# A change to a kernel

A Trainium2 kernel in raw Bass. Each change is traced through the code before it is run; then its result is given, and at the end why.

## The inputs

From the reference program:

~~~python
D_MODEL = 2048
BATCH = 1
SEQ = 256
DEPTH = 1
ATTN_WIDTH = D_MODEL // 2
ATTN_HEAD_DIM = 128
N_ATTN_HEADS = ATTN_WIDTH // ATTN_HEAD_DIM
SSM_WIDTH = D_MODEL - ATTN_WIDTH
SSM_HEAD_DIM = 64
N_SSM_HEADS = SSM_WIDTH // SSM_HEAD_DIM
N_SSM_GROUPS = 2
SSM_HEADS_PER_GROUP = N_SSM_HEADS // N_SSM_GROUPS
D_STATE = 128
SSM_CONV = 4
SSM_CHUNK = 256
SSM_CONV_CH = SSM_WIDTH + 2 * N_SSM_GROUPS * D_STATE
MOBA_BLOCK = 256
MOBA_TOPK = 3
MOBA_Q_CHUNK = 32
REL_BUCKETS = 32
REL_MAX_DIST = 128
FFN_DIM = 5632
FFN_CONV = 3
IN_COLS = 3 * ATTN_WIDTH + 2 * SSM_WIDTH + 2 * N_SSM_GROUPS * D_STATE + N_SSM_HEADS
EPS = 1e-6
D_MIX = D_MODEL
D_RWKV = D_MIX // 2
RWKV_HEAD = 64
RWKV_HEADS = D_RWKV // RWKV_HEAD
D_POOL = D_MIX - D_RWKV
POOL_WINDOWS = (2, 4, 8, 16)
N_POOL_GROUPS = len(POOL_WINDOWS)
POOL_GROUP = D_POOL // N_POOL_GROUPS
DECAY_LORA = max(32, int(round(1.8 * D_RWKV ** 0.5 / 32)) * 32)
AAA_LORA = max(32, int(round(1.8 * D_RWKV ** 0.5 / 32)) * 32)
def setup_inputs(seed=0):
    out = dict(first_inputs(seed))
    for name, value in second_inputs(seed + 1).items():
        if name != "x":
            out[name + "_2"] = value
    return out
def setup_inputs(seed=0):
    import zlib
    import numpy as np
    out = dict(_drawn_inputs(seed))
    spreads = {}
    factors = {'b_ada': 3.378,
     'norm_mix_g': 2.854,
     'attn_norm_g': 4.889,
     'conv_ssm_b': 8.0,
     'd_skip': 21.514,
     'ssm_norm_g': 4.38,
     'norm_ffn_g': 3.214,
     'conv_ffn_b': 8.0,
     'b_ada_2': 3.534,
     'w2_2': 2.808,
     'a0_2': 5.474,
     'ln_x_w_2': 5.15,
     'ln_x_b_2': 33.223,
     'pool_b_2': 21.428,
     'conv_b_2': 8.0,
     'pool_scale_2': 3.737,
     'norm2_g_2': 3.203}
    for name, (base, spread) in spreads.items():
        noise = np.random.default_rng([zlib.crc32(name.encode()), seed]).standard_normal(out[name].shape)
        drawn = base * np.exp(spread * noise) if base else spread * noise
        out[name] = jnp.asarray(drawn.astype(out[name].dtype))
    for name, factor in factors.items():
        out[name] = (out[name] * factor).astype(out[name].dtype)
    return out
~~~

## The kernel

This version passes the check below. Parts that the changes do not touch are left out, as marked.

~~~python
from contextlib import ExitStack
import numpy as np
import concourse.bass as bass
from concourse import mybir
F32 = mybir.dt.float32
F32R = mybir.dt.float32r
ALU = mybir.AluOpType
ACT = mybir.ActivationFunctionType
AX_X = mybir.AxisListType.X
P = 128
D = 2048
T = 256
KT = D // P
# ... lines 14 to 26 left out
LN_SHIFT = 20
LN2 = float(np.log(2.0))
ADA_FIRST = 32
# ... lines 30 to 41 stand in the diff
U_DN1B = U_UP1B + 4 * FFN_B
U_LORA = U_DN1B + 2 * FFN_B
U_POOL = U_LORA + LORA_TILES
# ... lines 45 to 47 left out
U_DN2A = U_UP2A + 4 * FFN_A
U_UP2B = U_DN2A + 2 * FFN_A
U_DN2B = U_UP2B + 4 * FFN_B
# ... lines 51 to 57 stand in the diff
MODS = 6 * KT
PARAMS = [("b_ada", 2 * MODS), ("mix_g", KT), ("ffn_g", KT), ("final_g", KT), ("mix_g2", KT), ("ffn_g2", KT),
          ("final_g2", KT), ("attn_g", HT), ("ssm_g", HT), ("ssm_cw", 48), ("ssm_cb", 12), ("d_skip", HT),
# ... lines 61 to 70 left out
CCOL, _n = {}, 0
for _name, _w in CONSTS:
    CCOL[_name] = _n
# ... lines 74 to 107 left out
class Steps:
    def __init__(self, eng, sem):
        self.eng, self.sem, self.off, self.k = eng, sem, 0, 0
    def add(self, ins):
        ins.then_inc(self.sem, 1)
        self.k += 1
    def settle(self):
        self.eng.wait_ge(self.sem, self.off + self.k)
    def link(self, ins):
        self.add(ins)
        self.settle()
def build_program(nc, a, out):
    with ExitStack() as ctx:
        def sem(name):
            return ctx.enter_context(nc.semaphore(name))
        def sb(stack, name, shape, dt=F32):
            return stack.enter_context(nc.sbuf_tensor(name, shape, dt))
        with ExitStack() as under:
            w_lo = sb(under, "w_lo", [P, 4, UNIT], F32R)
        w_raw = sb(ctx, "w_raw", [P, 4, UNIT])
# ... lines 128 to 134 stand in the diff
            pool_raw = sb(under, "pool_raw", [P, HT, T])
        x = sb(ctx, "x", [P, KT, T])
        h_hi = sb(ctx, "h_hi", [P, KT, T], F32R)
        h_lo = sb(ctx, "h_lo", [P, KT, T], F32R)
        par = sb(ctx, "par", [P, NPAR])
        mod = sb(ctx, "mod", [P, 2 * MODS])
        gain = sb(ctx, "gain", [P, KT])
        half_shift = sb(ctx, "half_shift", [P, 1])
        ident = sb(ctx, "ident", [P, P])
        ones = sb(ctx, "ones", [P, P])
        with ExitStack() as under:
            scan_m = sb(under, "scan_m", [P, T])
            lora_wa = sb(under, "lora_wa", [P, 2, P])
# ... lines 148 to 153 stand in the diff
            conv_y = sb(s, "conv_y", [P, 2, 4, T])
            silu_g = sb(s, "silu_g", [P, 2, T])
            prod = sb(s, "prod", [P, 2, T])
        with ExitStack() as s:
# ... lines 158 to 163 left out
            qk = sb(s, "qk", [P, 16, T])
# ... lines 165 to 168 left out
            with ExitStack() as t:
                bias = [sb(t, "bias", [P, 4, T]), bias_b]
# ... lines 171 to 183 left out
        with ExitStack() as s:
# ... lines 185 to 199 left out
            with ExitStack() as t:
# ... lines 201 to 206 left out
                tok = [sb(t, f"tok{i}", [P, 3, 2, P]) for i in range(2)]
# ... lines 208 to 215 left out
        scratch = nc.dram_tensor("bias_rows", [HEADS, 384], F32, kind="Internal")
        w_loaded = [sem(f"w_loaded{i}") for i in range(4)]
        ada_loaded = [sem(f"ada_loaded{i}") for i in range(2)]
        par_in, c_in, c2_in, x_in, relb_in = sem("par_in"), sem("c_in"), sem("c2_in"), sem("x_in"), sem("relb_in")
# ... lines 220 to 226 stand in the diff
        n_t, n_hi, n_lo = sem("n_t"), sem("n_hi"), sem("n_lo")
        x_ready = sem("x_normed")
        hid_tap, hid_silu, hid_prod, hid_hi_s, hid_lo_s = (
            sem("hid_tap"), sem("hid_silu"), sem("hid_prod"), sem("hid_hi_ready"), sem("hid_lo_ready"))
        down_evac = sem("down_evac")
        stored = sem("stored")
        con_in, wkv_con_in, pool_in = sem("con_in"), sem("wkv_con_in"), sem("pool_in")
        bias_built, bias_out, bias_in = sem("bias_built"), sem("bias_out"), [sem(f"bias_in{b}") for b in range(2)]
        lora_wa_in, lora_g_in, x_out = sem("lora_wa_in"), sem("lora_g_in"), sem("x_out")
        x_back = [sem(f"x_back{i}") for i in range(3)]
        def pcol(name, j=0, n=1, rows=P):
            return par[0:rows, PCOL[name] + j:PCOL[name] + j + n]
        def at(t3, j):
            return t3[:, bass.ds(j, 1), :].rearrange("p a t -> p (a t)")
        def col(t2, j):
            return t2[:, bass.ds(j, 1)]
        def pc(name, j):
            return par[:, bass.ds(PCOL[name] + j, 1)]
        made = {}
        def S(name):
            if name not in made:
                made[name] = sem(name)
            return made[name]
# ... lines 250 to 255 stand in the diff
            return ps[:, b, a0:a1]
        def chunk_runs(eng, c0, c1, e0, body):
            n = (c1 - c0) // 2
            if n >= 2:
                with eng.Fori(0, n) as i:
                    body(i * 2 + c0, (e0 + c0) % 2)
                    body(i * 2 + (c0 + 1), (e0 + c0 + 1) % 2)
                c0 += 2 * n
            for c in range(c0, c1):
                body(c, (e0 + c) % 2)
        def down_order(e_next):
            first = 8 * (e_next % 2)
# ... lines 268 to 270 left out
        def _(sp):
            def load_w(u, slot, first=False):
                if not first:
                    sp.wait_ge(units_used, u - 1)
                src = a["w_stream"][bass.ds(u, 1)].rearrange("a p n -> p (a n)")
                sp.dma_start(w_raw[:, slot], src).then_inc(w_loaded[slot], 16)
            def units(u0, u1):
                n = (u1 - u0) // 4
                if n >= 2:
                    with sp.Fori(0, n) as g:
                        for j in range(4):
                            load_w(4 * g + (u0 + j), (u0 + j) % 4)
# ... lines 283 to 309 stand in the diff
            for b in range(2):
                if b:
                    sp.wait_ge(n_lo, N_ATT)
                else:
                    sp.wait_ge(S("ssm_y"), 8)
                src = bass.AP(tensor=scratch, offset=b * 4 * 384, ap=[[1, P], [384, 4], [1, T]])
                sp.dma_start(bias[b][:], src).then_inc(bias_in[b], 16)
# ... lines 317 to 320 left out
            sp.dma_start(recip[:].rearrange("p a t -> p (a t)"), a["consts"][:, CCOL["recip"]:CCOL["recip"] + 1024]).then_inc(pool_in, 16)
            sp.dma_start(wcon[:], a["consts"][:, CCOL["head64"]:CCOL["tri"]]).then_inc(wkv_con_in, 16)
            def load_lora_wa(i):
                src = a["lora_wa"][2 * i:2 * i + 2].rearrange("a p n -> p a n")
                sp.dma_start(lora_wa[:], src).then_inc(lora_wa_in, 16)
            def load_lora_g(i):
                src = a["lora_g"][2 * i:2 * i + 2].rearrange("a p k n -> p a k n")
# ... lines 328 to 358 left out
        def ssm_head(pe, mm, h):
            pe.wait_ge(S("lm"), h + 1)
            j, rows = h // 2, slice(64 * (h % 2), 64 * (h % 2) + 64)
            if h % 2 == 0 and j >= 2:
                pe.wait_ge(S("ssm_y"), j - 1)
            xs = slice(64 * h, 64 * h + 64)
# ... lines 365 to 389 left out
        def wkv_pe(pe, mm, pair, i):
            head64 = wk_const("head64", P)
            both = groups(i)
            units = beside(i)
# ... lines 394 to 514 left out
            for s, g, b in both:
                pe.wait_ge(S("u"), of(i, 4, 3, s))
                for k, src, n in ((0, u_tok[s], 0), (1, tok[s][:, 2], 2)):
                    for t in range(2):
                        for h, p in enumerate(HALVES):
                            for e, rows in enumerate(HALVES):
                                last = mm(ps[rows, b + h, T + t * 64:T + t * 64 + 64], src[p, t, rows],
                                          mats[s][p, 2 * e + t, n, :], start=k == 0 and t == 0, stop=k == 1 and t == 1,
                                          skip_group_check=True)
# ... lines 524 to 544 left out
        def _(pe):
# ... lines 546 to 554 left out
            def three(o, hi, lo, r_hi, r_lo, first, last, **kw):
                mm(o, hi, r_hi, start=first, stop=False, **kw)
                mm(o, hi, r_lo, start=False, stop=False, **kw)
                return mm(o, lo, r_hi, start=False, stop=last, **kw)
            def chunk(u0, e0, n0, kind, n_all=UNITS, i0=0):
                def body(c, par_):
                    pe.wait_ge(act_evac, c + (e0 + 1))
                    pe.wait_ge(dve_evac, c + (e0 + 1))
                    for i in range(i0, 4):
                        pe.wait_ge(lo_ready, 4 * c + (u0 + i + 1))
                        pe.wait_ge(n_lo, min(n0 + (16 if kind == "tile" else 4 * i + 4), n_all))
                        w_h, w_l = w_hi[:, slot_of(i, u0) % 2], w_lo[:, slot_of(i, u0)]
# ... lines 567 to 589 left out
            def down(u0, hc0, e_next, n):
                pe.wait_ge(act_evac, e_next + 2)
                pe.wait_ge(dve_evac, e_next + 2)
                def body(b, first=False):
                    for i in range(4):
                        pe.wait_ge(hid_lo_s, 2 * b + (hc0 + i // 2 + 1))
                        pe.wait_ge(lo_ready, 4 * b + (u0 + i + 1))
                        w_h, w_l = w_hi[:, slot_of(i, u0) % 2], w_lo[:, slot_of(i, u0)]
                        for j in range(16):
                            w = slice(j * P, j * P + P)
                            o = ps[:, j // 2, (j % 2) * T:(j % 2) * T + T]
                            last = three(o, w_h[:, w], w_l[:, w], at(hid_hi, 4 * b + i),
                                         at(hid_lo, 4 * b + i), first and i == 0 and j % 2 == 0, False,
                                         skip_group_check=True)
# ... lines 604 to 610 left out
            def pair(u, n, k0, first, n0=None, ks=(0, 8)):
# ... lines 612 to 614 left out
                w_h, w_l = w_hi[:, u % 2], w_lo[:, u % 4]
# ... lines 616 to 622 left out
                if ks[1] == 8:
                    last.then_inc(units_used, 1)
            def lora_tile(i):
                u = U_LORA + i
                pe.wait_ge(lo_ready, u + 1)
                w_h, w_l = w_hi[:, u % 2], w_lo[:, u % 4]
                o = ps[:, (C_LORA + i // 2) % 2, (i % 2) * T:(i % 2) * T + T]
                for k in range(KT):
                    if i == 0:
                        pe.wait_ge(n_lo, N_H2 + k + 1)
                    w = slice(k * P, k * P + P)
                    last = three(o, w_h[:, w], w_l[:, w], h_hi[:, k], h_lo[:, k], k == 0, k == KT - 1)
# ... lines 635 to 643 stand in the diff
            for j in range(4):
                last = nc.tensor.transpose(ps[:, 0, 16 * j:16 * j + 16], dtcs[:, j // 2, (j % 2) * P:(j % 2) * P + P],
# ... lines 646 to 744 left out
        def wkv_act(act, A, hi_unit, evac, i):
            both = groups(i)
            units = [u[0] for u in beside(i)]
# ... lines 748 to 817 left out
            if i == 2:
                nc.scalar.copy(h_hi[:, 0:4], y_raw[:]).then_inc(n_hi, 4)
            for s, g, b in both:
                act.wait_ge(S("y_var"), g + 1)
                A(wtmp[s][:, 1], wtmp[s][:, 1], ACT.Ln).then_inc(S("y_ln"), 1)
            for s, g, b in both:
                act.wait_ge(S("y_ln"), g + 1)
                A(wtmp[s][:, 1], wtmp[s][:, 1], ACT.Exp, scale=-0.5).then_inc(S("y_rsqrt"), 1)
            if i >= 2:
                for s, g, b in both:
                    act.wait_ge(n_t, N_RWKV + g + 1)
                    nc.scalar.copy(h_hi[:, g], wtmp[s][:, 2]).then_inc(n_hi, 1)
        @block.scalar
        def _(act):
            A = nc.scalar.activation
            act.nop().then_inc(act_evac, 2)
            def hi(c, i, u0):
# ... lines 835 to 845 stand in the diff
                act.wait_ge(units_used, 4 * c + (u0 + 4 + 2))
            def stat(s, tiles, dst_free, down_done=None):
                act.wait_ge(n_lo, dst_free)
                for k, src in enumerate(tiles):
# ... lines 850 to 854 left out
                    A(tmp[:, q % 4], src, ACT.Square).then_inc(sq_ready, 1)
            def root(s):
                act.wait_ge(var_ready, s + 1)
                A(rstd[:, s % 2], rstd[:, s % 2], ACT.Sqrt).then_inc(root_ready, 1)
            def norm(n0, dst, shifts):
                for k in range(len(shifts)):
                    act.wait_ge(n_t, n0 + k + 1)
                    A(h_hi[:, dst + k], tmp[:, (n0 + k) % 4], ACT.Identity, bias=shifts[k]).then_inc(n_hi, 1)
            def stream(u0, e0, c0, c1, evac, u_next):
                hi(c0, 2, u0)
                hi(c0, 3, u0)
                def body(c, par_):
                    hi(c, 0, u0)
                    hi(c, 1, u0)
                    evac[0](c - 1, 1 - par_)
                    hi(c, 2, u0)
                    evac[1](c - 1, 1 - par_)
                    hi(c, 3, u0)
                    evac[2](c - 1, 1 - par_)
                chunk_runs(act, c0 + 1, c1, e0, body)
                hi(0, 0, u_next)
                for f in evac:
                    f(c1 - 1, (e0 + c1 - 1) % 2)
                hi(0, 1, u_next)
            def none(c, par_):
                pass
            xs = [x[:, k] for k in range(KT)]
            zero = [pcol("zero")] * KT
            act.wait_ge(c_in, 16)
# ... lines 884 to 892 stand in the diff
                    act.nop().then_inc(act_evac, 1)
                elif c < 4:
                    for i in range(4):
                        j = 4 * (c - 1) + i
# ... lines 897 to 918 stand in the diff
                hi(c, 2, U_IN1)
                in1_silu(c - 1, (c - 1) % 2)
                hi(c, 3, U_IN1)
                if c == 3:
                    act.wait_ge(S("dt_in"), 1)
                    A(sp_w[:, 1], sp_w[:, 1], ACT.Exp).then_inc(S("dt_exp"), 1)
# ... lines 925 to 931 stand in the diff
                A(lm[:, h % 4], lm[:, h % 4], ACT.Exp).then_inc(S("decay"), 1)
            for g in range(2):
                act.wait_ge(S("ssm_gated"), g + 1)
                stat(1 + g, [xbc[:, 4 * g + k] for k in range(4)], N_H1 + 16)
# ... lines 936 to 938 left out
            for b in range(2):
                act.wait_ge(S("logits"), b + 1)
                A(logit[b][:], logit[b][:], ACT.Exp).then_inc(S("exps"), 1)
            for b in range(2):
                act.wait_ge(S("probs_turned"), b + 1)
                nc.scalar.copy(prob_t[b][:], ps[:, 4 * b:4 * b + 4, 0:384]).then_inc(S("prob_t"), 1)
# ... lines 945 to 1234 left out
        def _(dve):
            V = nc.vector
            stt, ts, tt = V.scalar_tensor_tensor, V.tensor_scalar, V.tensor_tensor
            steps = Steps(dve, dve_step)
            dve.nop().then_inc(dve_evac, 2)
            def lo(c, i, u0):
                if absent(c, i, u0):
                    return
                slot = slot_of(i, u0)
                dve.wait_ge(hi_ready, 4 * c + (u0 + i + 1))
                tt(w_lo[:, slot], w_raw[:, slot], w_hi[:, slot % 2].bitcast(F32), ALU.subtract).then_inc(lo_ready, 1)
            def lo_unit(u):
                dve.wait_ge(hi_ready, u + 1)
                tt(w_lo[:, u % 4], w_raw[:, u % 4], w_hi[:, u % 2].bitcast(F32), ALU.subtract).then_inc(lo_ready, 1)
# ... lines 1249 to 1266 stand in the diff
            def inverse(s):
                dve.wait_ge(root_ready, s + 1)
                V.reciprocal(rstd[:, s % 2], rstd[:, s % 2]).then_inc(rstd_ready, 1)
                dve.wait_ge(rstd_ready, s + 1)
            def norm(n0, s, src, gains, shifts, dst):
                for k0 in range(0, len(src), 4):
                    dve.wait_ge(n_lo, n0 + k0)
                    for k in range(k0, k0 + 4):
                        stt(out=tmp[:, (n0 + k) % 4], in0=src[k], scalar=gains[k], in1=rstd[:, s % 2], op0=ALU.mult,
                            op1=ALU.mult).then_inc(n_t, 1)
                    for k in range(k0, k0 + 4):
                        dve.wait_ge(n_hi, n0 + k + 1)
# ... lines 1279 to 1285 stand in the diff
            def finish(c, e0, evac, u_next):
                lo(0, 0, u_next)
# ... lines 1288 to 1290 left out
            def stream(u0, e0, c0, c1, evac, p0, pairs, u_next=None):
                def some_ada(c, i, odd):
                    for q in ada_after(pairs, i):
                        ada(pairs * c + (p0 - pairs * c0 + q), (p0 + q + pairs * (odd - c0)) % 2)
                for i in range(4):
                    if i >= 2:
                        lo(c0, i, u0)
                    some_ada(c0, i, c0 % 2)
                def body(c, par_):
                    lo(c, 0, u0)
                    some_ada(c, 0, (par_ - e0) % 2)
                    lo(c, 1, u0)
                    evac[0](c - 1, 1 - par_)
                    some_ada(c, 1, (par_ - e0) % 2)
                    lo(c, 2, u0)
                    evac[1](c - 1, 1 - par_)
                    some_ada(c, 2, (par_ - e0) % 2)
                    lo(c, 3, u0)
                    evac[2](c - 1, 1 - par_)
                    some_ada(c, 3, (par_ - e0) % 2)
                chunk_runs(dve, c0 + 1, c1, e0, body)
                if u_next is not None:
                    finish(c1 - 1, e0, evac, u_next)
# ... lines 1314 to 1321 left out
                pass
            xs = [x[:, k] for k in range(KT)]
# ... lines 1324 to 1335 stand in the diff
                    steps.link(ts(sp_w[:, 0], ps[0:16, 4 * par_ + FIRST_IN1, 0:T], pcol("dt_bias", rows=16), None, ALU.add))
                    stt(out=sp_w[:, 1], in0=sp_w[:, 0], scalar=-1.0, in1=sp_w[:, 0], op0=ALU.mult,
# ... lines 1338 to 1344 stand in the diff
                            last = stt(out=xbc[:, j, d:T], in0=ps[:, 4 * par_ + i, 0:T - d],
                                       scalar=pcol("ssm_cw", 4 * j + 3 - d), in1=xbc[:, j, d:T], op0=ALU.mult,
                                       op1=ALU.add)
                            if d == 3 and i == 3:
                                last.then_inc(dve_evac, 1)
                            else:
# ... lines 1351 to 1363 stand in the diff
                NA = sp_w[:, 4, 0:1]
                dve.wait_ge(S("dt_exp"), 2)
                steps.link(ts(SV, EV, 2.0, None, ALU.add))
                steps.link(V.reciprocal(SV, SV))
# ... lines 1368 to 1370 left out
                for k in range(8, 0, -1):
                    steps.link(stt(out=EV, in0=EV, scalar=1.0 / (2 * k + 1), in1=S2, op0=ALU.add, op1=ALU.mult))
                steps.link(stt(out=EV, in0=EV, scalar=1.0, in1=SV, op0=ALU.add, op1=ALU.mult))
                steps.link(ts(XV, XV, 0.0, None, ALU.max))
                steps.link(stt(out=dtcs[:, 0], in0=EV, scalar=2.0, in1=XV, op0=ALU.mult, op1=ALU.add))
# ... lines 1376 to 1395 stand in the diff
            dve.wait_ge(S("cb"), 1)
            dve.wait_ge(con_in, 48)
# ... lines 1398 to 1433 left out
            head_y(SSM_HEADS - 1)
            dve.wait_ge(S("ssm_y"), 8)
# ... lines 1436 to 1447 stand in the diff
                for i in range(4):
                    h = 4 * b + i
                    stt(out=logit[b][:, i, 0:T], in0=ps[:, h, 0:T], scalar=P ** -0.5, in1=bias[b][:, i, ::-1],
# ... lines 1451 to 1460 left out
            for b in range(2):
                dve.wait_ge(S("exps"), b + 1)
                V.tensor_reduce(att_s[b][:, 0:4], logit[b][:, :, 0:T], AX_X, ALU.add)
                steps.link(V.tensor_reduce(att_s[b][:, 4:8], logit[b][:, :, T:384], AX_X, ALU.add))
                steps.link(V.reciprocal(att_r[b][:], att_s[b][:]))
                for q, (o, n) in enumerate(((0, T), (T, P))):
# ... lines 1467 to 1472 stand in the diff
            def add_to_x(u0, gate0):
                def f(c, par_):
                    chunk_done(c, u0)
                    for i in range(4):
                        last = stt(out=at(x, 4 * c + i), in0=bank(4 * par_ + i), scalar=col(mod, 4 * c + (gate0 + i)),
                                   in1=at(x, 4 * c + i), op0=ALU.mult, op1=ALU.add)
                    last.then_inc(dve_evac, 1)
                return (f, none, none)
            def hidden(e0, hc0, par_name):
                def taps(c, par_):
                    dve.wait_ge(act_evac, c + (e0 + 3))
# ... lines 1484 to 1496 left out
                def rest(c, par_):
                    dve.wait_ge(hid_hi_s, c + (hc0 + 1))
                    tt(hid_lo[:, bass.ds(2 * c, 2)], prod[:], hid_hi[:, bass.ds(2 * c, 2)].bitcast(F32),
                       ALU.subtract).then_inc(hid_lo_s, 1)
                return (taps, product, rest)
            def down(u0, n, gate0, p0, pairs, e_next, done, u_next=None):
# ... lines 1503 to 1512 left out
                else:
                    with dve.Fori(1, n // 4) as b:
# ... lines 1515 to 1522 stand in the diff
                    if k % 4 == 3:
                        last.then_inc(down_evac, 1)
# ... lines 1525 to 1532 stand in the diff
            norm(N_F1, 4, xs, gains_of(SCALE_F, "ffn_g"), [mod[:, SHIFT_F + k:SHIFT_F + k + 1] for k in range(KT)], 0)
            ev = hidden(UP1A, 0, "fcw")
            stream(U_UP1A, UP1A, 0, 8, ev, 80, 2)
# ... lines 1536 to 1565 left out
            dve.nop().then_inc(S("mu1"), 1)
            steps.add(ts(ka1[:], pcol("k_a", 0, HT), -1.0, 1.0, ALU.mult, ALU.add))
            steps.add(V.memset(half_shift[:], 0.5 * LN_SHIFT * LN2))
            var(6, D)
# ... lines 1570 to 1576 stand in the diff
                for i in tiles:
                    dst, n = ((wa_in, P), (g_in[:, 0], P), (g_in[:, 1], 32))[i]
                    last = stt(out=dst[0:n, 1:T], in0=ps[0:n, c % 2, (i % 2) * T:(i % 2) * T + T - 1],
                               scalar=pcol("mu_tail", i, rows=n), in1=dst[0:n, 1:T], op0=ALU.mult, op1=ALU.add)
                last.then_inc(dve_evac, 1)
            def pool_group(j):
                g, c = 3 - j, C_POOL + j
                dve.nop().then_inc(dve_evac, 1)
                dve.wait_ge(act_evac, c + 3)
                k = slice(2 * g, 2 * g + 2)
                src, dst = u_pool, pool_t
                for m in range(g + 1):
# ... lines 1589 to 1591 left out
                    src, dst = dst, (pool_t2 if dst is pool_t else pool_t)
                steps.link(tt(dst[:, k], src[:, k], recip[:, g].unsqueeze(1).to_broadcast([P, 2, T]), ALU.mult))
                tt(u_pool[:, k], dst[:, k], u_pool[:, k], ALU.subtract).then_inc(S("pool_means"), 1)
            def rkv_evac(i, n):
                c, u = rkv_chunk(i, n)
                dve.wait_ge(act_evac, c + 3)
# ... lines 1598 to 1601 left out
                last.then_inc(dve_evac, 1)
            def add_half(j):
                dve.wait_ge(units_used, U_OUT2 + j + 3)
                for s in range(2):
                    k = 2 * (j % 8) + s
                    last = stt(out=x[:, k], in0=ps[:, (OUT2 + j) % 2, s * T:s * T + T],
# ... lines 1608 to 1616 stand in the diff
            lo_unit(U_POOL)
            lora_evac((0, 1), C_LORA)
# ... lines 1619 to 1640 stand in the diff
                    for k in range(HT):
                        ts(pool_raw[:, k], ps[:, 2 + k // 2, (k % 2) * T:(k % 2) * T + T], pcol("pool_b", k), pcol("pool_s", k),
                           ALU.add, ALU.mult).then_inc(n_t, 1)
            dve.wait_ge(wkv_con_in, 32)
            dve.wait_ge(n_t, N_RWKV)
            dve.nop().then_inc(S("wk_free"), 2)
# ... lines 1647 to 1649 left out
            for j in (5, 6, 7):
                lo_unit(U_OUT2 + (7, 8, 9)[j - 5])
                add_half(j)
            for j in range(8):
# ... lines 1654 to 1660 stand in the diff
                 [mod[:, MODS + SHIFT_F + k:MODS + SHIFT_F + k + 1] for k in range(KT)], 0)
            ev = hidden(UP2A, FFN_A + FFN_B, "fcw2")
            stream(U_UP2A, UP2A, 0, 8, ev, 176, 2)
# ... lines 1664 to 1674 left out
        def _(pool):
# ... lines 1676 to 1686 left out
            def load_ada(pair, slot):
                pool.wait_ge(ada_done, pair - 1)
                src = a["ada_stream"][bass.ds(pair, 1)].rearrange("a p n -> p (a n)")
# ... lines 1690 to 1701 left out
def _units(w):
    k, n = w.shape
    return w.reshape(k // 512, 4, P, n // 512, 512).transpose(3, 0, 2, 1, 4).reshape(-1, P, UNIT)
# ... lines 1705 to 1707 left out
def _tile_units(w):
    full = np.zeros((D, 512), w.dtype)
    full[:, :w.shape[1]] = w
    return full.reshape(KT, P, 4, P).transpose(2, 1, 0, 3).reshape(4, P, UNIT)
# ... lines 1712 to 1715 left out
def lay_out(i):
    w_in, w_in2 = i["w_in"][0], i["w_in_2"][0]
    g_first = _ffn_order(np.arange(FFN), np.arange(FFN, 2 * FFN))
    g_second = _ffn_order(np.arange(FFN, 2 * FFN), np.arange(FFN))
    def ffn(up, dn, order):
# ... lines 1721 to 1728 stand in the diff
              + [_pair_units(w_in2[:, 1024 * n + 256 * j:1024 * n + 256 * j + 256]) for j in range(4) for n in range(3)]
              + [_pair_units(i["w_out_2"][0][WIDTH:]), _pair_units(i["w_out_2"][0][:WIDTH])]
# ... lines 1731 to 1733 left out
    ada = [i[n][0].T.reshape(MODS, P, D)
# ... lines 1735 to 1782 left out
~~~

## The check

Each version is built for the chip and then run in the instruction-level simulator with its race detector on. The run must end, and the outputs must be finite and agree with the reference within bounds. A version can fail by a data race, a semaphore race, a deadlock, NaN or inf, wrong values, a read of memory that it has not written, or a refusal by the build. The simulator fills memory that was never written with NaN and refuses most reads of bytes that still belong to an earlier tile. The race detector takes semaphore waits and drains, with what follows from them, as order. Queue order serves between TensorE's matmuls and transposes, except in the row-tile case below; on another engine it does not order a compute instruction's write after an earlier compute instruction's read, whatever the distance. It also counts as data races, when nothing orders them, two engines on one PSUM bank and 32-partition quadrant, reads included; two matmuls from different row tiles of one tiling mode into one bank and quadrant; and two Pool instructions in which different Q7 cores both read or both write the same 16 partitions, the cores being counted from each operand's start partition. A wait on an engine's compute instruction covers its earlier compute instructions. Most reads of SBUF or PSUM bytes last written under another tensor's name are refused, padding included.

## Change 1, to the kernel above

~~~diff
--- before.py
+++ after.py
@@ -30,12 +30,13 @@
 WKV_ADA = 170
 FFN_A, FFN_B = 12, 10
 UNIT = 2048
-IN1, OUT1, UP1A, UP1B = 0, 12, 16, 28
-C_LORA, C_POOL, C_RKV, OUT2, UP2A, UP2B = 38, 40, 44, 56, 72, 84
+IN1, OUT1, UP1A, UP1B = 2, 10, 14, 26
+C_LORA, C_POOL, C_RKV, OUT2, UP2A, UP2B = 36, 38, 42, 54, 70, 82
 FIRST_IN1 = 3
 LORA_TILES = 3
-U_IN1 = -FIRST_IN1
-U_OUT1 = U_IN1 + 48
+U_QK = 0
+U_IN1 = U_QK + KT - FIRST_IN1
+U_OUT1 = U_IN1 + 32
 U_UP1A = U_OUT1 + 16
 U_DN1A = U_UP1A + 4 * FFN_A
 U_UP1B = U_DN1A + 2 * FFN_A
@@ -51,7 +52,7 @@
 UNITS = U_DN2B + 2 * FFN_B
 assert UNITS % 4 == 0 and U_UP2A % 4 == 0
 def absent(c, i, u0):
-    return isinstance(c, int) and c == 0 and (u0, i) in {(U_IN1, 0), (U_IN1, 1), (U_IN1, 2)}
+    return isinstance(c, int) and c == 0 and u0 == U_IN1 and i < FIRST_IN1
 def slot_of(i, u0):
     return (u0 + i) % 4
 SHIFT_M, SCALE_M, GATE_M, SHIFT_F, SCALE_F, GATE_F = (KT * i for i in range(6))
@@ -128,7 +129,6 @@
         w_hi = sb(ctx, "w_hi", [P, 2, UNIT], F32R)
         ada_raw = sb(ctx, "ada_raw", [P, 2, D])
         ada_c = sb(ctx, "ada_c", [P, D])
-        ada_sum = sb(ctx, "ada_sum", [P, 1])
         with ExitStack() as under:
             rk_a = sb(under, "rk_a", [P, 4, T])
             y_raw = sb(under, "y_raw", [P, 4, T])
@@ -148,6 +148,8 @@
         rstd = sb(ctx, "rstd", [P, 2, T])
         tmp = sb(ctx, "tmp", [P, 4, T])
         ps = ctx.enter_context(nc.psum_tensor("ps", [P, 8, 512], F32))
+        with ExitStack() as s:
+            first_raw = sb(s, "first_raw", [P, 4, D])
         with ExitStack() as s:
             hid_hi = sb(s, "hid_hi", [P, 2 * FFN_A, T], F32R)
             hid_lo = sb(s, "hid_lo", [P, 2 * FFN_A, T], F32R)
@@ -220,7 +222,8 @@
         hi_ready, lo_ready = sem("hi_ready"), sem("lo_ready")
         units_used = sem("units_used")
         act_evac, dve_evac = sem("act_evac"), sem("dve_evac")
-        ada_done, mod_done, c_ready = sem("ada_done"), sem("mod_done"), sem("c_ready")
+        ada_done, c_ready = sem("ada_done"), sem("c_ready")
+        first_loaded = [sem(f"first_loaded{i}") for i in range(4)]
         dve_step = sem("dve_step")
         sq_ready, sq_used, var_ready, root_ready, rstd_ready = (
             sem("sq_ready"), sem("sq_used"), sem("var_ready"), sem("root_ready"), sem("rstd_ready"))
@@ -250,6 +253,8 @@
         STATS = [16, 4, 4, 8, 16, 16, 16, 16, 16]
         sq_base = [sum(STATS[:i]) for i in range(len(STATS) + 1)]
         N_H1, N_SSM, N_ATT, N_F1, N_H2, N_POOL, N_RWKV, N_F2 = 0, 16, 24, 32, 48, 64, 72, 80
+        def first_pair(q):
+            return (SHIFT_M, SCALE_M)[q % 2] + q // 2
         def ada_after(pairs, i):
             return range(pairs - 4 + i, pairs - 3 + i) if 0 <= pairs - 4 + i < pairs else ()
         def bank(b, a0=0, a1=T):
@@ -283,27 +288,29 @@
                     u0 += 4 * n
                 for u in range(u0, u1):
                     load_w(u, u % 4)
+            def load_first_ada(q):
+                if q >= 4:
+                    sp.wait_ge(ada_done, q - 3)
+                src = a["ada_stream"][first_pair(q)]
+                sp.dma_start(first_raw[:, q % 4], src).then_inc(first_loaded[q % 4], 16)
             sp.dma_start(ada_c[:], a["c"].partition_broadcast(P)).then_inc(c_in, 16)
-            def load_first_ada(q, slot, first=False):
-                if not first:
-                    sp.wait_ge(ada_done, q - 3)
-                src = a["ada_stream"][bass.ds(q, 1)].rearrange("a p n -> p (a n)")
-                sp.dma_start(w_raw[:, slot], src).then_inc(w_loaded[slot], 16)
-            for q in range(4):
-                load_first_ada(q, q, True)
             sp.dma_start(par[:], a["params"]).then_inc(par_in, 16)
+            load_first_ada(0)
+            load_first_ada(1)
+            sp.dma_start(ones[:], a["consts"][:, CCOL["ones"]:CCOL["ones"] + P]).then_inc(con_in, 16)
             sp.dma_start(x[:], a["x_t"]).then_inc(x_in, 16)
+            load_first_ada(2)
+            load_first_ada(3)
+            load_w(U_QK, 0, True)
+            load_w(U_QK + 1, 1, True)
             sp.dma_start(ident[:], a["consts"][:, CCOL["ident"]:CCOL["ident"] + P]).then_inc(con_in, 16)
-            sp.dma_start(ones[:], a["consts"][:, CCOL["ones"]:CCOL["ones"] + P]).then_inc(con_in, 16)
             sp.dma_start(tri[:], a["consts"][:, CCOL["tri"]:CCOL["tri"] + T]).then_inc(con_in, 16)
             sp.dma_start(relb[:], a["rel_bias"]).then_inc(relb_in, 16)
-            with sp.Fori(1, ADA_FIRST // 4) as b:
-                for i in range(4):
-                    load_first_ada(4 * b + i, i)
-            for i in range(4):
-                sp.wait_ge(ada_done, ADA_FIRST - 3 + i)
-                load_w(i, i, True)
-            units(4, U_OUT1 + 4)
+            for k in range(2, KT):
+                load_first_ada(2 * k)
+                load_first_ada(2 * k + 1)
+                load_w(U_QK + k, k % 4, k < 4)
+            units(KT, U_OUT1 + 4)
             sp.wait_ge(bias_built, 1)
             sp.dma_start(scratch.ap(), bias_row[:]).then_inc(bias_out, 16)
             sp.wait_ge(bias_out, 16)
@@ -635,9 +642,18 @@
                 last.then_inc(units_used, 1)
             pe.wait_ge(con_in, 48)
             stat(0)
+            for k in range(KT):
+                pe.wait_ge(n_lo, N_H1 + k + 1)
+                pe.wait_ge(lo_ready, U_QK + k + 1)
+                w_h, w_l = w_hi[:, k % 2], w_lo[:, k % 4]
+                for j in range(16):
+                    w = slice(j * P, j * P + P)
+                    last = three(ps[:, j // 2, (j % 2) * T:(j % 2) * T + T], w_h[:, w], w_l[:, w], h_hi[:, k], h_lo[:, k],
+                                 k == 0 and j % 2 == 0, False, skip_group_check=True)
+                last.then_inc(units_used, 1)
             chunk(U_IN1, IN1, N_H1, "tile", i0=FIRST_IN1)(0, 0)
-            chunk_runs(pe, 1, 10, IN1, chunk(U_IN1, IN1, N_H1, "cols"))
-            chunk_runs(pe, 10, 12, IN1, chunk(U_IN1, IN1, N_H1, "tok"))
+            chunk_runs(pe, 1, 6, IN1, chunk(U_IN1, IN1, N_H1, "cols"))
+            chunk_runs(pe, 6, 8, IN1, chunk(U_IN1, IN1, N_H1, "tok"))
             pe.wait_ge(act_evac, OUT1 + 2)
             pe.wait_ge(dve_evac, OUT1 + 2)
             pe.wait_ge(S("decays"), 1)
@@ -835,11 +851,11 @@
                 if absent(c, i, u0):
                     return
                 slot = slot_of(i, u0)
-                act.wait_ge(w_loaded[slot], 16 * c + 16 * ((u0 + i) // 4 + 1 + ADA_FIRST // 4))
+                act.wait_ge(w_loaded[slot], 16 * c + 16 * ((u0 + i) // 4 + 1))
                 act.wait_ge(units_used, 4 * c + (u0 + i + 1))
                 nc.scalar.copy(w_hi[:, slot % 2], w_raw[:, slot]).then_inc(hi_ready, 1)
             def hi_unit(u):
-                act.wait_ge(w_loaded[u % 4], 16 * (u // 4 + 1 + ADA_FIRST // 4))
+                act.wait_ge(w_loaded[u % 4], 16 * (u // 4 + 1))
                 act.wait_ge(units_used, u + 1)
                 nc.scalar.copy(w_hi[:, u % 2], w_raw[:, u % 4]).then_inc(hi_ready, 1)
             def chunk_done(c, u0):
@@ -884,9 +900,18 @@
             A(ada_c[:], ada_c[:], ACT.Silu).then_inc(c_ready, 1)
             act.wait_ge(x_in, 16)
             stat(0, xs, 0)
+            hi_unit(U_QK)
+            hi_unit(U_QK + 1)
             root(0)
-            act.wait_ge(par_in, 16)
-            norm(N_H1, 0, [mod[:, SHIFT_M + k:SHIFT_M + k + 1] for k in range(KT)])
+            for k in range(KT):
+                act.wait_ge(n_t, N_H1 + k + 1)
+                A(h_hi[:, k], tmp[:, k % 4], ACT.Identity, bias=mod[:, SHIFT_M + k:SHIFT_M + k + 1]).then_inc(n_hi, 1)
+                if k:
+                    hi_unit(U_QK + k + 1)
+            act.wait_ge(units_used, U_QK + KT + 2)
+            for e in range(2):
+                nc.scalar.copy(qk[:, 8 * e:8 * e + 4].rearrange("p (b a) t -> p b (a t)", b=2),
+                               ps[:, 4 * e:4 * e + 2, :]).then_inc(act_evac, 1)
             def in1_evac(c, par_):
                 chunk_done(c, U_IN1)
                 if c == 0:
@@ -897,22 +922,17 @@
                         last = A(xbc[:, j], bank(4 * par_ + i), ACT.Identity, bias=pcol("ssm_cb", j),
                                  scale=pcol("ssm_cw", 4 * j + 3))
                     last.then_inc(act_evac, 1)
-                elif c < 8:
+                elif c < 6:
                     j = 4 * (c - 4)
-                    nc.scalar.copy(qk[:, j:j + 2], ps[:, 4 * par_:4 * par_ + 2, 0:T]).then_inc(act_evac, 1)
-                elif c < 10:
-                    j = 4 * (c - 8)
                     A(z_ssm[:, j:j + 4], ps[:, 4 * par_:4 * par_ + 4, 0:T], ACT.Silu).then_inc(act_evac, 1)
                 else:
-                    o = 512 * (c - 10)
+                    o = 512 * (c - 6)
                     nc.scalar.copy(v_tok[:, 0, o:o + 512], ps[:, 4 * par_, :]).then_inc(act_evac, 1)
             def in1_silu(c, par_):
                 if 1 <= c < 4:
-                    act.wait_ge(dve_evac, c + 3)
+                    act.wait_ge(dve_evac, c + (IN1 + 3))
                     A(xbc[:, 4 * (c - 1):4 * c], xbc[:, 4 * (c - 1):4 * c], ACT.Silu).then_inc(S("xbc_silu"), 1)
-            for i in range(4):
-                hi(0, i, U_IN1)
-            for c in range(1, 12):
+            for c in range(1, 8):
                 hi(c, 0, U_IN1)
                 hi(c, 1, U_IN1)
                 in1_evac(c - 1, (c - 1) % 2)
@@ -925,7 +945,7 @@
                     act.wait_ge(par_in, 16)
                     A(sp_w[:, 4, 0:1], pcol("a_log", rows=16), ACT.Exp).then_inc(S("dt_exp"), 1)
             hi(0, 0, U_OUT1)
-            in1_evac(11, 1)
+            in1_evac(7, 1)
             hi(0, 1, U_OUT1)
             for h in range(SSM_HEADS):
                 act.wait_ge(S("decay_diff"), h + 1)
@@ -1249,18 +1269,17 @@
             def chunk_done(c, u0):
                 dve.wait_ge(units_used, 4 * c + (u0 + 4 + 2))
             def ada(pair, slot):
-                dve.wait_ge(mod_done, pair)
                 dve.wait_ge(ada_loaded[slot], 8 * pair - 8 * slot - 8 * (ADA_FIRST - 2))
-                ada_sums(pair, ada_raw[:, slot])
-            def ada_sums(pair, rows):
+                ada_sum(pair, ada_raw[:, slot])
+            def ada_sum(pair, rows):
                 stt(out=rows, in0=rows, scalar=1.0, in1=ada_c[:], op0=ALU.mult, op1=ALU.mult,
-                    accum_out=ada_sum[:, 0:1]).then_inc(ada_done, 1)
-                dve.wait_ge(ada_done, pair + 1)
-                tt(col(mod, pair), ada_sum[:, 0:1], pc("b_ada", pair), ALU.add).then_inc(mod_done, 1)
-            def first_ada(pair, b, slot):
-                dve.wait_ge(mod_done, pair)
-                dve.wait_ge(w_loaded[slot], 16 * b + 16)
-                ada_sums(pair, w_raw[:, slot])
+                    accum_out=col(mod, pair)).then_inc(ada_done, 1)
+            def first_ada(q):
+                dve.wait_ge(first_loaded[q % 4], 16 * (q // 4 + 1))
+                ada_sum(first_pair(q), first_raw[:, q % 4])
+            def mod_bias(m0, n):
+                dve.wait_ge(ada_done, m0 + n)
+                steps.link(tt(mod[:, m0:m0 + n], mod[:, m0:m0 + n], pcol("b_ada", m0, n), ALU.add))
             def var(s, width, b=0):
                 dve.wait_ge(sq_used, sq_base[s + 1])
                 ts(rstd[:, s % 2], bank(b), 1.0 / width, EPS, ALU.mult, ALU.add).then_inc(var_ready, 1)
@@ -1279,7 +1298,7 @@
                         stt(out=h_lo[:, dst + k], in0=tmp[:, (n0 + k) % 4], scalar=shifts[k],
                             in1=h_hi[:, dst + k].bitcast(F32), op0=ALU.add, op1=ALU.subtract).then_inc(n_lo, 1)
             def gains_of(scale0, name):
-                dve.wait_ge(mod_done, scale0 + KT)
+                mod_bias(scale0 - KT, 2 * KT)
                 steps.link(stt(out=gain[:], in0=mod[:, scale0:scale0 + KT], scalar=1.0, in1=pcol(name, 0, KT),
                                op0=ALU.add, op1=ALU.mult))
                 return [gain[:, k:k + 1] for k in range(KT)]
@@ -1324,12 +1343,34 @@
             zero = [pcol("zero")] * KT
             dve.wait_ge(c_ready, 1)
             dve.wait_ge(par_in, 16)
-            with dve.Fori(0, ADA_FIRST // 4) as b:
-                for i in range(4):
-                    first_ada(4 * b + i, b, i)
+            steps.link(ts(gain[:], pcol("b_ada", SCALE_M, KT), 1.0, None, ALU.add))
+            for q in range(4):
+                first_ada(q)
             var(0, D)
             inverse(0)
-            norm(N_H1, 0, xs, gains_of(SCALE_M, "mix_g"), [mod[:, SHIFT_M + k:SHIFT_M + k + 1] for k in range(KT)], 0)
+            for k in range(KT):
+                if k >= 2:
+                    first_ada(2 * k)
+                    first_ada(2 * k + 1)
+                dve.wait_ge(ada_done, 2 * k + 2)
+                m, g = slice(SHIFT_M + k, SHIFT_M + k + 1), slice(k, k + 1)
+                steps.add(tt(mod[:, m], mod[:, m], pcol("b_ada", SHIFT_M + k), ALU.add))
+                steps.add(stt(out=gain[:, g], in0=mod[:, SCALE_M + k:SCALE_M + k + 1], scalar=gain[:, g], in1=pcol("mix_g", k),
+                              op0=ALU.add, op1=ALU.mult))
+                steps.settle()
+                if k >= 4:
+                    dve.wait_ge(n_lo, N_H1 + k - 3)
+                stt(out=tmp[:, k % 4], in0=x[:, k], scalar=gain[:, g], in1=rstd[:, 0], op0=ALU.mult,
+                    op1=ALU.mult).then_inc(n_t, 1)
+                lo_unit(U_QK + k)
+                dve.wait_ge(n_hi, N_H1 + k + 1)
+                stt(out=h_lo[:, k], in0=tmp[:, k % 4], scalar=mod[:, m], in1=h_hi[:, k].bitcast(F32), op0=ALU.add,
+                    op1=ALU.subtract).then_inc(n_lo, 1)
+            lo(0, FIRST_IN1, U_IN1)
+            dve.wait_ge(units_used, U_QK + KT + 2)
+            for e in range(2):
+                V.tensor_copy(qk[:, 8 * e + 4:8 * e + 8].rearrange("p (b a) t -> p b (a t)", b=2),
+                              ps[:, 4 * e + 2:4 * e + 4, :]).then_inc(dve_evac, 1)
             def in1_evac(c, par_):
                 chunk_done(c, U_IN1)
                 if c == 0:
@@ -1338,7 +1379,7 @@
                         op1=ALU.min).then_inc(S("dt_in"), 1)
                     dve.nop().then_inc(dve_evac, 1)
                 elif c < 4:
-                    dve.wait_ge(act_evac, c + 3)
+                    dve.wait_ge(act_evac, c + (IN1 + 3))
                     for d in range(1, 4):
                         for i in range(4):
                             j = 4 * (c - 1) + i
@@ -1351,13 +1392,10 @@
                                 steps.add(last)
                         if d < 3:
                             steps.settle()
-                elif c < 8:
-                    j = 4 * (c - 4) + 2
-                    V.tensor_copy(qk[:, j:j + 2], ps[:, 4 * par_ + 2:4 * par_ + 4, 0:T]).then_inc(dve_evac, 1)
-                elif c < 10:
+                elif c < 6:
                     dve.nop().then_inc(dve_evac, 1)
                 else:
-                    o = 512 * (c - 10)
+                    o = 512 * (c - 6)
                     V.tensor_copy(v_tok[:, 1, o:o + 512], ps[:, 4 * par_ + 1, :]).then_inc(dve_evac, 1)
             def softplus():
                 XV, EV, SV, S2 = (sp_w[:, i] for i in range(4))
@@ -1376,20 +1414,25 @@
                 steps.link(ts(SV, dtcs[:, 0], NA, -1.0, ALU.mult, ALU.mult))
                 steps.link(V.memset(S2, 1.0))
                 V.tensor_tensor_scan(dtcs[:, 1], S2, SV, 0.0, ALU.mult, ALU.add).then_inc(S("decays"), 1)
-            for c in range(12):
-                lo(c, 0, U_IN1)
-                lo(c, 1, U_IN1)
-                if c:
-                    in1_evac(c - 1, (c - 1) % 2)
-                ada(32 + 3 * c, (c + 0) % 2)
-                lo(c, 2, U_IN1)
-                ada(33 + 3 * c, (c + 1) % 2)
-                lo(c, 3, U_IN1)
-                ada(34 + 3 * c, (c + 2) % 2)
-                if c == 5:
+            pair = ADA_FIRST
+            def next_ada(n=1):
+                nonlocal pair
+                for _ in range(n):
+                    ada(pair, pair % 2)
+                    pair += 1
+            in1_ada = ((0, 0, 0, 1), (1, 1, 1, 1), (0, 1, 1, 1), (0, 1, 1, 1), (0, 1, 1, 1), (1, 1, 1, 1), (0, 1, 0, 1),
+                       (1, 1, 1, 1))
+            for c in range(8):
+                for i in range(4):
+                    if c:
+                        lo(c, i, U_IN1)
+                    if c and i == 1:
+                        in1_evac(c - 1, (c - 1) % 2)
+                    next_ada(in1_ada[c][i])
+                if c == 6:
                     softplus()
             lo(0, 0, U_OUT1)
-            in1_evac(11, 1)
+            in1_evac(7, 1)
             lo(0, 1, U_OUT1)
             dve.wait_ge(S("dt_turned"), 1)
             V.tensor_copy(dt_tok[:].rearrange("p a h -> p (a h)"), ps[:, 0, 0:64]).then_inc(S("dt_tok"), 1)
@@ -1436,12 +1479,15 @@
             for g in range(2):
                 tt(xbc[:, 4 * g:4 * g + 4], xbc[:, 4 * g:4 * g + 4], z_ssm[:, 4 * g:4 * g + 4],
                    ALU.mult).then_inc(S("ssm_gated"), 1)
+            next_ada()
             var(1, 512)
+            next_ada()
             var(2, 512)
             inverse(1)
             inverse(2)
             norm(N_SSM, 1, [xbc[:, k] for k in range(4)], [pcol("ssm_g", k) for k in range(4)], zero, HT)
             norm(N_SSM + 4, 2, [xbc[:, 4 + k] for k in range(4)], [pcol("ssm_g", 4 + k) for k in range(4)], zero, HT + 4)
+            next_ada(2)
             for b in range(2):
                 dve.wait_ge(S("scores"), b + 1)
                 dve.wait_ge(bias_in[b], 16)
@@ -1467,6 +1513,8 @@
                     last = tt(logit[b][:, :, o:o + n], logit[b][:, :, o:o + n],
                               att_r[b][:, 4 * q:4 * q + 4].unsqueeze(2).to_broadcast([P, 4, n]), ALU.mult)
                 last.then_inc(S("probs"), 1)
+            next_ada(4)
+            assert pair == 64
             var(3, WIDTH)
             inverse(3)
             norm(N_ATT, 3, [qk[:, k] for k in range(HT)], [pcol("attn_g", k) for k in range(HT)], zero, 0)
@@ -1515,8 +1563,9 @@
                         body(b, 0)
                 if u_next is not None:
                     lo(0, 0, u_next)
+                if done % 8 == 4:
+                    mod_bias(gate0, KT)
                 dve.wait_ge(units_used, u0 + n + 2)
-                dve.wait_ge(mod_done, gate0 + KT)
                 for k, j in enumerate(down_order(e_next)):
                     last = stt(out=x[:, j], in0=ps[:, j // 2, (j % 2) * T:(j % 2) * T + T], scalar=mod[:, gate0 + j:gate0 + j + 1],
                                in1=x[:, j], op0=ALU.mult, op1=ALU.add)
@@ -1525,8 +1574,8 @@
                 if u_next is not None:
                     lo(0, 1, u_next)
                 dve.wait_ge(down_evac, done)
-            dve.wait_ge(mod_done, GATE_M + KT)
-            stream(U_OUT1, OUT1, 0, 4, add_to_x(U_OUT1, GATE_M), 68, 3, U_UP1A)
+            mod_bias(GATE_M, KT)
+            stream(U_OUT1, OUT1, 0, 4, add_to_x(U_OUT1, GATE_M), 64, 4, U_UP1A)
             dve.wait_ge(dve_evac, UP1A + 2)
             var(4, D)
             inverse(4)
@@ -1570,7 +1619,7 @@
             inverse(6)
             norm(N_H2, 6, xs, gains_of(MODS + SCALE_M, "mix_g2"),
                  [mod[:, MODS + SHIFT_M + k:MODS + SHIFT_M + k + 1] for k in range(KT)], 0)
-            def next_ada(pair):
+            def one_ada(pair):
                 ada(pair, pair % 2)
             def lora_evac(tiles, c):
                 dve.wait_ge(act_evac, c + 3)
@@ -1608,9 +1657,10 @@
                                scalar=mod[:, MODS + GATE_M + k:MODS + GATE_M + k + 1], in1=x[:, k], op0=ALU.mult, op1=ALU.add)
                 last.then_inc(dve_evac, 1)
             def first_add(j):
+                if j == 0:
+                    mod_bias(MODS + GATE_M, KT)
                 if j in (0, 2, 4):
                     dve.wait_ge(x_back[j // 2], 16)
-                    dve.wait_ge(mod_done, MODS + GATE_M + KT)
                 add_half(j)
             pair = 157
             lo_unit(U_LORA + 2)
@@ -1619,22 +1669,22 @@
             lo_unit(U_POOL + 1)
             lora_evac((2,), C_LORA + 1)
             lo_unit(U_POOL + 2)
-            next_ada(pair)
+            one_ada(pair)
             lo_unit(U_POOL + 3)
             dve.wait_ge(pool_in, 32)
             pool_group(0)
             for j in range(1, 4):
                 lo_unit(U_POOL + 2 * j + 2)
-                next_ada(pair + 2 * j - 1)
+                one_ada(pair + 2 * j - 1)
                 lo_unit(U_POOL + 2 * j + 3)
                 pool_group(j)
-                next_ada(pair + 2 * j)
+                one_ada(pair + 2 * j)
             for n in range(3):
                 lo_unit(U_RKV + 2 * n + 2)
-                next_ada(pair + 7 + 2 * n)
+                one_ada(pair + 7 + 2 * n)
                 lo_unit(U_RKV + 2 * n + 3)
                 rkv_evac(0, n)
-                next_ada(pair + 8 + 2 * n)
+                one_ada(pair + 8 + 2 * n)
                 if n == 1:
                     dve.wait_ge(x_out, 16)
                     dve.wait_ge(S("pooled"), 1)
@@ -1654,7 +1704,7 @@
                 lo_unit(U_OUT2 + 10 + j)
                 add_half(8 + j)
                 if j < 6:
-                    next_ada(WKV_ADA + j)
+                    one_ada(WKV_ADA + j)
             var(7, D, 7)
             inverse(7)
             norm(N_F2, 7, xs, gains_of(MODS + SCALE_F, "ffn_g2"),
@@ -1721,8 +1771,8 @@
         u = _units(up[:, order])
         d = dn.reshape(FT, P, D)
         return [u[:4 * FFN_A], d[:2 * FFN_A], u[4 * FFN_A:], d[2 * FFN_A:]]
-    stream = ([_tile_units(w_in[:, 5632:])[:4 - FIRST_IN1], _units(w_in[:, 3072:4096]), _units(w_in[:, 5120:5632]),
-               _units(w_in[:, :2048]), _units(w_in[:, 4096:5120]), _units(w_in[:, 2048:3072]), _units(i["w_out"][0])]
+    stream = ([w_in[:, :2048].reshape(KT, P, D), _tile_units(w_in[:, 5632:])[:4 - FIRST_IN1], _units(w_in[:, 3072:4096]),
+               _units(w_in[:, 5120:5632]), _units(w_in[:, 4096:5120]), _units(w_in[:, 2048:3072]), _units(i["w_out"][0])]
               + ffn(i["w_up"][0], i["w_down"][0], g_first)
               + [_tile_units(w_in2[:, 3072:3360])[:LORA_TILES]]
               + [_pair_units(w_in2[:, 3360 + 256 * g:3616 + 256 * g]) for g in (3, 2, 1, 0)]
~~~

### Trace

1. Hunks, in order.
 - Constants: IN1=2, OUT1=10, later chunk numbers lowered by 2; U_QK=0, U_IN1=13, U_OUT1=45. `absent` is restated.
 - Buffers: `ada_sum` goes; `first_raw` [P,4,D] joins a scoped stack. `mod_done` goes; `first_loaded[4]` comes; `first_pair` added.
 - SP: first ada rows go to `first_raw`, interleaved with `w_raw` loads; constant loads reordered.
 - PE: a 16-unit QK pass over 8 PSUM banks; IN1 has 8 chunks.
 - ACT: `w_loaded` counts lose the ada term; norm 1 is interleaved with `hi_unit`; QK evacuation; a `par_in` wait goes.
 - DVE: sums go into `mod`; `mod_bias`; first norm rewritten; new ada schedule; `mod_done` waits replaced.
 - Host: stream reordered.

2. Unit layout. The new stream is 16 + 1 + 8 + 4 + 8 + 8 = 45 units before w_out. U_OUT1 = 13+32 = 45, and the old value was -3+48 = 45, so all later unit numbers stand. Chunk 0 has only unit 16 (dt), chunks 1-3 the conv inputs, 4-5 z, 6-7 v. The branches `c < 4`, `c < 6`, else agree.

3. `w_loaded`. Unit 16: slot (13+3)%4=0, wait 16*(16//4+1)=80; slot 0 carries units 0,4,8,12,16, which is five loads. Unit 17: c=1, i=0, slot 1, wait 16+16*4=80, also five loads. `units(16, 49)` issues 32 loads in its loop and then unit 48.

4. Weight buffer reuse. `chunk_done` expects u+4+2, so `units_used` starts 2 ahead. `load_w(4)` waits 3, meaning unit 0 is consumed. `w_lo` was released before `w_raw` was taken, so they share bytes; the load waits for PE, DVE's `lo_unit` waits `hi_ready`, and ACT's read precedes that. `hi_unit(2)` waits 3, so unit 0 has left `w_hi[0]`.

5. Can the interleaved start lock? DVE k=0 needs only `hi_ready` 1 and `n_hi` 1, and the `units_used` waits ahead of them on ACT are met by the initial 2. ACT at k=1 runs `hi_unit(2)`, which needs PE unit 0, which needs `n_lo` 1 and `lo_ready` 1: present. DVE k=2 first does q=4,5; SP loaded them after `ada_done` 1,2. In the middle, DVE k=8 needs `hi_unit(8)`, which needs unit 6, hence `n_lo` 7: issued at k=6. SP before `load_w(8)` waits `ada_done` 13 and 14 for q=16,17, i.e. q=12,13, summed at DVE k=6, and `units_used` 7, i.e. unit 4. Last: ACT k=15 runs `hi_unit(16)` after unit 14. `lo(0, 3, U_IN1)` waits 17 and is met. No cycle.

6. `first_raw` rotation. q=4 waits `ada_done` 1, q=31 waits 28: the earlier user of the slot is summed. Each semaphore carries one load in flight, so the full multiple of 16 means landed, which is what the Trainium skill asks under "Why a DMA increments its semaphore by 16 and not by 1".

7. First norm arithmetic and hazards. `gain` starts as b+1 under `steps.link`. After `ada_done` 2k+2 the gain is (sum + gain)*mix_g, and shift gets b. `steps.settle()` precedes the readers. `tmp[k%4]` is rewritten after `n_lo` k-3 and, through the earlier `n_hi` wait, after ACT's read. The squares in `tmp` are covered by `sq_used` 16 in `var(0, D)`.

8. The removed ACT `par_in` wait: the next ACT read of `par` is in chunk 1. ACT has by then waited `n_t`, incremented by DVE after its own `par_in` wait. Closed.

9. QK in PSUM. Tile j lies in bank j//2, half j%2. `start` is set at k=0, even j only; the odd half finds its bits clear and overwrites. The statistic in bank 0 is read by `var` before `n_lo` 1. ACT copies banks 0-1, then 4-5; DVE 2-3, then 6-7, into `qk` 8e..8e+3 and 8e+4..8e+7: tile order kept. PE's chunk 0 needs both evac counts at 3, i.e. banks 0-3 released; chunk 1 needs 4, i.e. banks 4-7.

10. IN1 counts. After chunk 0 `act_evac` = 5, after chunk 1, 6; DVE waits c+5 = 6. `dve_evac` matches for the Silu. Bank parity holds because IN1 and OUT1 are even. `softplus` at c=6 follows ACT's Exp issued in its c=3 trip; PE wants `decays` only after all chunks.

11. Ada bookkeeping. The table sums to 1+4+3+3+3+4+2+4 = 24, then 1+1+2+4 = 8, reaching 64. OUT1 adds 4 chunks x 4 = 64..79, with slots i%2. The wait for pair 32 is 256-240 = 16. `nonlocal pair` binds the local of the DVE function. `first_pair` gives 0,16,1,17,... and fills exactly 0..31.

12. Is each bias added once and after its sum? GATE_M: waits 48. SHIFT_F/SCALE_F: `mod_bias(48, 32)` waits 80, reached. First down, `done` 4: waits 96, after 80..95. Second layer: 96..127 before norm, 128..143 at `first_add(0)`, 144..175 once pair 175 is summed, gate at `done` 12. The second down of each layer skips it through `done % 8 == 4`. The actual `done` arguments are left out; four increments per down give 4, 8, 12, 16.

13. `first_raw` overlays the next stacks, 32 KiB from their base. `hid_*` is later. `xbc`, `qk`, `z_ssm` are written after PE finished QK or IN1 units, which needs `n_lo` 16 and so `ada_done` 32. Space does not grow: the hidden stack alone takes 24+24+8+2+2 = 60 KiB.

14. What else could be written there early? `tri`, `relb` and `bias_row` are filled near the start, and none is among the printed permanent tensors. SP loads `tri` and `relb` with no `ada_done` wait before them. Their allocations are in omitted lines; if they lie within 32 KiB of the base, a race follows. With `xbc` (12 KiB), `z_ssm`, `v_tok` and `qk` in the same stack there is room for them beyond 32 KiB, but the order is not printed. No collision is established.

15. Con loads: three increments precede any wait on SP, so PE's `con_in` 48 is met. Pool's load loop is partly left out; its printed wait `pair - 1` fits the new pace.

16. Weighing: counts, PSUM handover, bias order and startup progress all close on printed lines. The riskiest new access is the `first_raw` overlay; the DVE wait on `ada_done`, carried by `n_lo`, closes it for the large tensors, while early constants stay unseen. A pass is forecast, with a data race there as the alternative.

Verdict before the run: it passes the check (chance of passing: 70 in 100).

### Result

The version failed with a semaphore race.

~~~text
SemaphoreRace: Activation (I-12159) increments semaphore 114:act_evac from 4 to 5 and is not ordered after PE (I-1298)'s wait for it >= 4, which can be met by Activation (I-12151) (incremented it to 4) and also by this update: on hardware the wait may pass after either.
~~~

## Trying a fix

The message sets PE's wait for `act_evac` >= 4 against ACT's update from 4 to 5. After the initial 2, ACT's two new `qk` copies bring 3 and 4, and the `act.nop()` in `in1_evac(0)` brings 5. The nop follows `units_used` 19, the end of PE's chunk 0, but that chunk waited only for 3; chunk 1's wait for 4 comes later. Nothing orders the nop after the second copy's completion, so the new copies set the fault off. ACT has to wait for its own 4 before the nop. DVE's matching nop follows a `steps.link`. The same slip may sit in `pool_group(0)`: `ada` lost its wait on its own sum, which had ordered `lora_evac`'s increment of `dve_evac` to 40 before the nop that gives 41. A wait for `c + 2` gives that order on its own.

~~~diff
--- before.py
+++ after.py
@@ -916,4 +916,5 @@
                 chunk_done(c, U_IN1)
                 if c == 0:
+                    act.wait_ge(act_evac, IN1 + 2)
                     act.nop().then_inc(act_evac, 1)
                 elif c < 4:
@@ -1631,4 +1632,5 @@
             def pool_group(j):
                 g, c = 3 - j, C_POOL + j
+                dve.wait_ge(dve_evac, c + 2)
                 dve.nop().then_inc(dve_evac, 1)
                 dve.wait_ge(act_evac, c + 3)
~~~

Both waits are met by increments their own engine issued earlier: `act_evac` 4 by the second `qk` copy, `dve_evac` 40 by `lora_evac`. They cannot lock, and each nop is then ordered after the increment that PE counts. Two risks remain: the bytes of `first_raw` under early constants whose allocation is left out, and further places in the left-out lines that relied on the wait dropped from `ada`. A pass is somewhat more likely than not. Chance of passing: 66 in 100.

The patched version passed the check.

The pass shows that the two waits together suffice; the patched version was not run on a chip. The first hunk cures the fault that the message reports, because it orders the chunk 0 nop after the second copy. The wait in `pool_group` is extra order whose need was not shown: it rests on lines left out, no message named it, and it was not tested alone. No part of the change is undone.

## Why change 1 failed

An increment outside a wait's count is harmless if it follows the wait or the counted increments. The Trainium skill's PSUM page says a nop waits for dispatch only. Before the change, the increment of `act_evac` ahead of chunk 0's nop came from another nop, not from a copy. Chip data was likely safe: chunk 1's matmuls need `lo_ready` 18, behind both engines' bank copies in queues the page calls strict FIFO.

The trace in hindsight. Step 9 went wrong where it says "chunk 1 needs 4, i.e. banks 4-7". The totals there and in step 10 are right, but the trace took a count of 4 to name the second copy. It did not ask whether the next increment follows that copy's completion or PE's wait. Step 16 repeats the error when it says that the counts and the PSUM handover close.

In the steady IN1 loop the question is settled: `in1_evac(c - 1, (c - 1) % 2)` stands before `hi(c, 2, U_IN1)`, so the last units of each chunk imply the previous evacuation. Chunk 0 here has one unit, converted ahead of the copies, so its end says nothing of the second copy on ACT. On DVE the same shape is harmless, because `steps.link` in the chunk 0 branch waits for an instruction behind both of its copies. Comparing the two branches shows the gap.

The doubt in step 14 about early constants was not reported, and the patched version moves no buffer.

To carry over. When a pipeline's first chunk is shortened or a new evacuation is put before it, check for each threshold wait that every increment it does not count follows either the wait or the increments that the wait counts. Look hardest at increments on a `nop`, which can overtake an engine instruction still in flight.
